# A change to a kernel

A Trainium2 kernel in Tile for eight cores. Each change is traced through the code before it is run; then its result is given, and at the end why.

## The inputs

From the reference program:

~~~python
D_MODEL = 1024
BATCH = 1
SEQ = 256
DEPTH = 2
GRID_W = 64
CTX_LEN = 256
N_BRANCH = 4
BRANCH_WIDTH = 256
POOL_WIDTH = 256
POOL_GROUPS = 4
POOL_GROUP_DIM = POOL_WIDTH // POOL_GROUPS
POOL_WINDOWS = (2, 4, 8, 16)
NA_HEADS = 4
NA_HEAD_DIM = 64
NA_WIDTH = NA_HEADS * NA_HEAD_DIM
NA_ROWS = 8
NA_COLS = 16
DIFF_HEADS = 4
DIFF_HEAD_DIM = 32
DIFF_QK_WIDTH = DIFF_HEADS * 2 * DIFF_HEAD_DIM
DIFF_V_WIDTH = DIFF_HEADS * 2 * DIFF_HEAD_DIM
MLA_HEADS = 4
MLA_NOPE_DIM = 64
MLA_ROPE_DIM = 32
MLA_V_DIM = 64
MLA_Q_RANK = 256
MLA_KV_RANK = 128
FFN_HIDDEN = 2816
N_ADA = 9
ROPE_BASE = 10000.0
Q_BLOCK = 128
NORM_EPS = 1e-6
NEG_INF = -1e30
MIX_SPLITS = (POOL_WIDTH, NA_WIDTH, NA_WIDTH, NA_WIDTH, DIFF_QK_WIDTH, DIFF_QK_WIDTH, DIFF_V_WIDTH, MLA_Q_RANK, MLA_KV_RANK, MLA_ROPE_DIM, N_BRANCH * D_MODEL)
MIX_IN_WIDTH = sum(MIX_SPLITS)
kernel_name = 'hybrid_pool_na_diff_mla_dit_block'
~~~

The reference program's inputs, by name, type and shape, before any split over the cores:

~~~text
x: bfloat16 [1, 256, 1024]
c: bfloat16 [1, 1024]
ctx: bfloat16 [1, 256, 1024]
c_ctx: bfloat16 [1024]
ada_w: bfloat16 [2, 1024, 9216]
ada_b: bfloat16 [2, 9216]
norm_g: bfloat16 [2, 3, 1024]
ffn_w_in: bfloat16 [2, 2, 1024, 5632]
ffn_w_out: bfloat16 [2, 2, 2816, 1024]
mix_w_in: bfloat16 [2, 1024, 6304]
pool_w: bfloat16 [2, 4, 64, 64]
pool_scale: bfloat16 [2, 256]
na_rpb: bfloat16 [2, 4, 15, 31]
diff_lambda: bfloat16 [2, 4, 32]
diff_subln_g: bfloat16 [2, 64]
mla_q_norm_g: bfloat16 [2, 256]
mla_kv_norm_g: bfloat16 [2, 128]
mla_w_qb: bfloat16 [2, 256, 384]
mla_w_kvb: bfloat16 [2, 128, 512]
branch_w_out: bfloat16 [2, 4, 256, 1024]
mix_w_out: bfloat16 [2, 1024, 1024]
final_norm_g: bfloat16 [1024]
~~~

## The kernel

This version passes the check below. Parts that the changes do not touch are left out, as marked.

~~~python
import math
import numpy as np
import ml_dtypes
import concourse.bass as bass
from concourse import mybir
BF = mybir.dt.bfloat16
F16 = mybir.dt.float16
F32 = mybir.dt.float32
I32 = mybir.dt.int32
ACT = mybir.ActivationFunctionType
ALU = mybir.AluOpType
AX = mybir.AxisListType
G8 = [list(range(8))]
ALL = ("core_a", "core_b", "hbm")
HEAD = ("core_b", "hbm")
LAT, CTX, HA, HB = 0, 1, 2, 3
# ... lines 17 to 31 left out
def _constants():
# ... lines 33 to 52 left out
    rope = np.stack([cos, sin], 1)
# ... lines 54 to 68 left out
def kernel(tc, ins, outs):
# ... lines 70 to 77 left out
    pid = nc.partition_id()
    half = pid // 4
    from contextlib import ExitStack
    with ExitStack() as st:
        wp = st.enter_context(tc.sbuf_pool(name="wp", bufs=1))
        ap_ = st.enter_context(tc.sbuf_pool(name="actp", bufs=1))
        pp = st.enter_context(tc.psum_pool(name="pp", bufs=8))
        dp = st.enter_context(tc.tile_pool(name="dp", bufs=1, space=bass.MemoryType.DRAM))
        def ps(shape, dt=F32):
            return pp.tile(shape, dt, tag="ps", name="ps")
# ... lines 88 to 90 left out
        def wload(dst, src, depth=2):
            i = nc.sync.dma_start(out=dst, in_=src)
            if len(chain) >= depth:
                tc.add_manual_dep(i.ins, chain[-depth].ins.name, SYNC, reason="few bulk loads in flight")
            chain.append(i)
            if pacing[0]:
                paced.append(i)
        def pump(k):
            for _ in range(min(k, len(paced))):
                tc.add_manual_dep(paced.pop(0).ins, pe_last[0].ins.name, SYNC, reason="load between exchanges")
        pe_last = [None]
# ... lines 102 to 116 left out
        def ada_src(l, lo, n):
            return ins["ada_w"][l, :, :].rearrange("(k p) n -> p k n", p=128)[:, :, bass.ds(pid * n + lo, n)]
        nc.scalar.dma_start(out=xin[:, 0, :], in_=ins["x"][0, :, :])
        adawA = wp.tile([128, 8, 256], BF, name="adawA")
        wload(adawA[:], ada_src(0, 0, 256))
        nc.scalar.dma_start(out=xin[:, 1, :], in_=ins["ctx"][0, :, :])
        nc.sync.dma_start(out=vecB[0:48, :], in_=ins["norm_g"][:, :, :].rearrange("l s (k p) -> (l s k) p", p=128))
        def load_ffn(l, f, between=None):
            wi = wp.tile([128, 8, 2, 352], BF, name=f"wi{l}{f}", tag="wi", bufs=2)
            src = ins["ffn_w_in"][l, f, :, :].rearrange("(k p) n -> p k n", p=128)
            for ab in range(2):
                for k2 in range(2):
                    wload(wi[:, 4 * k2:4 * k2 + 4, ab, :], src[:, 4 * k2:4 * k2 + 4, bass.ds(pid * 352 + ab * 2816, 352)])
            if between:
                between()
            wo = wp.tile([128, 3, 1024], BF, name=f"wo{l}{f}", tag="wo", bufs=2)
            so = ins["ffn_w_out"][l, f, :, :]
            wload(wo[:, 0:2, :], so[0:256, :].rearrange("(k p) n -> p k n", p=128))
            wload(wo[0:96, 2, :], so[256:352, :])
            return wi, wo
# ... lines 137 to 148 stand in the diff
                wload(kqv[:, :, i, 64:128], w[:, :, bass.ds(hd * 64 + o2, 64)], 3)
            qb = wp.tile([128, 2, 96], BF, name=f"wqb{l}", tag="wqb")
# ... lines 151 to 157 stand in the diff
            pw = wp.tile([64, 64], BF, name=f"wpw{l}", tag="wpw")
            wload(pw[:], ins["pool_w"][l, 0, :, :])
            gt = wp.tile([128, 8, 4, 128], BF, name=f"wg{l}", tag="wg")
            for i in range(4):
                wload(gt[:, :, i, :], w[:, :, bass.ds(pid * 128 + 2208 + 1024 * i, 128)])
            bw = wp.tile([64, 4, 4, 128], BF, name=f"wbw{l}", tag="wbw")
            wload(bw[:].rearrange("d i h n -> d (i h) n"),
                  ins["branch_w_out"][l, :, :, :].rearrange("i (h d) n -> d (i h) n", d=64))
            mo = wp.tile([128, 1024], BF, name=f"wmo{l}", tag="wmo")
            wload(mo[:], ins["mix_w_out"][l, :, :])
            d.update(pw=pw, gt=gt, bw=bw, mo=mo)
        W = {}
        adawB = wp.tile([128, 8, 896], BF, name="adawB", tag="adaw")
        def load_adaB():
            for k in range(0, 8, 2):
                wload(adawB[:, k:k + 2, :], ada_src(0, 2048, 896)[:, k:k + 2, :])
        W["f00"] = load_ffn(0, 0, load_adaB)
# ... lines 175 to 187 left out
        rope = wp.tile([128, 2, 256], F16, name="rope")
        ropeq = wp.tile([128, 2, 128], F16, name="ropeq")
# ... lines 190 to 219 left out
        ones = wp.tile([128, 128], BF, name="ones")
        nc.vector.memset(ones[:], 1.0 / 1024)
        epst = wp.tile([128, 32], BF, name="epst")
# ... lines 223 to 225 left out
        on128 = wp.tile([128, 1], BF, name="on128")
        nc.gpsimd.memset(on128[:], 1.0 / 128)
        on256 = wp.tile([128, 1], BF, name="on256")
# ... lines 229 to 248 left out
        gq = wp.tile([128, 4], F32, name="gq")
        gkv = wp.tile([128, 2], F32, name="gkv")
# ... lines 251 to 282 left out
        def rsqrt(shape, x, key):
            y = ap_.tile(shape, F32, tag=key + "y", name="rsy")
            t = ap_.tile(shape, F32, tag=key + "t", name="rst")
            r = ap_.tile(shape, F32, tag=key + "r", name="rsr")
            def fill():
                if pend:
                    pend.pop(0)()
            nc.vector.tensor_scalar(out=y[:].bitcast(I32), in0=x.bitcast(I32), scalar1=-0.5, scalar2=MAGIC,
                                    op0=ALU.mult, op1=ALU.add)
            fill()
            nc.vector.tensor_tensor(out=t[:], in0=y[:], in1=x, op=ALU.mult)
            fill()
            nc.vector.tensor_tensor(out=t[:], in0=t[:], in1=y[:], op=ALU.mult)
            fill()
            nc.vector.scalar_tensor_tensor(out=t[:], in0=t[:], scalar=RB, in1=t[:], op0=ALU.add, op1=ALU.mult)
            fill()
            nc.vector.scalar_tensor_tensor(out=r[:], in0=t[:], scalar=RA, in1=y[:], op0=ALU.add, op1=ALU.mult)
            return r
# ... lines 301 to 307 left out
        def ada_mm(w, n, key):
# ... lines 309 to 315 left out
            with tc.collective(replica_groups=G8, shared_outs=[every[:]], sems=1, stream="ada") as cc:
                inc = cc.remote_dma_broadcast_einops(every[:], mine[:], remote_sem=cc.sems[0], repeat="R p j s -> S p R j s")
                cc.wait_inc(cc.sems[0], inc, acquire=[every[:]])
# ... lines 319 to 343 left out
        sn = ["lat", "ctx", "lat", "ctx"]
        TK = [32, 32, 16, 16]
        MD = [0, 1, 0, 0]
        def buf(t, name, n, dt, bufs=1):
# ... lines 348 to 350 left out
        def send_part(t, part):
            rv = buf(t, "rv", 64, F16).rearrange("p (r n) -> p r n", r=8)
            with tc.collective(replica_groups=G8, shared_outs=[rv], sems=1, stream=sn[t]) as cc:
                inc = cc.remote_dma_broadcast_einops(rv, part.rearrange("p s k f -> p s (k f)"),
                                                     remote_sem=cc.sems[0], rearrange="R p S f -> S p R f")
                cc.wait_inc(cc.sems[0], inc, acquire=[rv])
# ... lines 357 to 366 left out
        def step_R(t, rv, l, s, loads=0):
            p = ps([128, 8, TK[t]])
            for r in range(8):
                pe_last[0] = nc.tensor.matmul(p[:].rearrange("p k f -> p (k f)"), lhsT=ident, rhs=rv[:, r, :], start=r == 0, stop=r == 7)
            pump(loads)
            hn = buf(t, "h", 8, F32, 2).rearrange("p (k f) -> p k f", k=8)
            nc.vector.tensor_tensor(out=hn, in0=h[t], in1=p[:], op=ALU.add)
            h[t] = hn
            square(t)
            scaled(t, vB[:, 48:56] if l == 2 else mods[l, 3 * s + 1][:, :, MD[t]])
# ... lines 377 to 393 left out
        def step_T(t, l, s):
            return gather_u(t, normed(t, mods[l, 3 * s][:, :, MD[t]]))
        def gather_u(t, xn):
            u = buf(t, "u", 64, F16).rearrange("p (r k f) -> p r k f", r=8, k=8)
            with tc.collective(replica_groups=G8, shared_outs=[u], sems=1, stream=sn[t]) as cc:
                inc = cc.remote_dma_broadcast_einops(u, xn, remote_sem=cc.sems[0], repeat="R p k f -> S p R k f")
                cc.wait_inc(cc.sems[0], inc, acquire=[u])
            return u
        def evac_part(part, ct, p, gate, t):
            g = gate[:, ct, MD[t]:MD[t] + 1]
            dst = part[:, :, ct, :]
            src = p.rearrange("p (s f) -> p s f", s=8)
            if ct & 2:
                nc.scalar.activation(out=dst, in_=src, func=ACT.Copy, scale=g)
            else:
                nc.vector.tensor_scalar(out=dst, in0=src, scalar1=g, scalar2=None, op0=ALU.mult)
        def warmup(n):
            p = ps([128, 512])
            for _ in range(n):
                nc.tensor.matmul(p[:], lhsT=ident, rhs=warmsrc[:], start=True, stop=True)
        def ffn(t, l, f, u):
# ... lines 415 to 436 left out
            gate = mods[l, 6 * f + 2]
            part = buf(t, "part", 64, F16).rearrange("p (s k f) -> p s k f", s=8, k=8)
            for hf in range(2):
                if hf == 0:
                    pa = [ps([128, 2, n]) for _ in range(2)]
                    dst = [pa[0][:, 0, :], pa[0][:, 1, :], pa[1][:, 0, :], pa[1][:, 1, :]]
                    order = [(m, c) for m in range(3) for c in range(4)]
                    first = (0, 2)
                else:
                    pa = [ps([128, 2, n]), ps([128, n]), ps([128, n])]
                    dst = [pa[0][:, 0, :], pa[0][:, 1, :], pa[1][:], pa[2][:]]
                    order = [(m, c) for c in range(4) for m in range(3)]
                    first = (0, 2, 3)
                for m, c in order:
                    mm = 128 if m < 2 else 96
                    ct = hf * 4 + c
                    nc.tensor.matmul(dst[c], lhsT=wo[0:mm, m, ct * 128:(ct + 1) * 128], rhs=hid[0:mm, m, :],
                                     start=m == 0 and c in first, stop=m == 2, skip_group_check=True)
                for c in (0, 2, 1, 3):
                    evac_part(part, hf * 4 + c, dst[c], gate, t)
                if hf == 1:
                    rvs[t] = send_part(t, part)
                yield
# ... lines 460 to 518 stand in the diff
            ta = ap_.tile([128, n], F32, tag=key + "ta", name="ta")
            tb = ap_.tile([128, n], F32, tag=key + "tb", name="tb")
            nc.vector.tensor_tensor(out=ta[64:128], in0=x[64:128], in1=table[64:128, 0, :], op=ALU.mult)
            nc.vector.tensor_tensor(out=tb[64:128], in0=p2[64:128], in1=table[64:128, 1, :], op=ALU.mult)
            nc.vector.tensor_tensor(out=x[64:128], in0=ta[64:128], in1=tb[64:128], op=ALU.add)
        nc_last = [None]
        dve_last = [None]
        def gates(t, l, u, M):
            w = W[f"m{l}"]
            tg = M["tg"] = ap_.tile([128, 4, 256], F32, tag=f"tg{t}", name="tg")
            for i2 in range(2):
                p = ps([128, 2, 256])
                for i in range(2):
                    for k in range(8):
                        nc_last[0] = nc.tensor.matmul(p[:, i, :], lhsT=w["gt"][:, k, i2 * 2 + i, :], rhs=u[:, :, k, :], start=k == 0, stop=k == 7)
                    if i == 0:
# ... lines 535 to 590 stand in the diff
            p2 = ps([96, n])
            nc.tensor.matmul(p2[64:96], lhsT=perm[64:96, 64:96], rhs=x[64:96], start=True, stop=True)
            ta = ap_.tile([128, n], F32, tag=key + "ta", name="ta")
            tb = ap_.tile([128, n], F32, tag=key + "tb", name="tb")
            nc.vector.tensor_tensor(out=ta[64:96], in0=x[64:96], in1=table[64:96, 0, :], op=ALU.mult)
            nc.vector.tensor_tensor(out=tb[64:96], in0=p2[64:96], in1=table[64:96, 1, :], op=ALU.mult)
            nc.vector.tensor_tensor(out=y[64:96], in0=ta[64:96], in1=tb[64:96], op=ALU.add)
        class Softmax:
            def __init__(self, parts, nk, row=None):
                self.nk, self.row = nk, row
                self.p = ps([128, 512])
                for lo, mms in parts:
                    for i, (a, b) in enumerate(mms):
                        nc.tensor.matmul(self.p[:, lo:lo + 256], lhsT=a, rhs=b, start=i == 0, stop=i == len(mms) - 1)
                nm = ap_.tile([128, 1], F32, tag="nm", name="nm", bufs=4)
                nc.vector.reduce_max(out=nm[:], in_=self.p[:, 0:nk], axis=AX.X, negate=True)
                if row is not None:
                    nr = ap_.tile([128, 1], F32, tag="nmr", name="nmr", bufs=4)
                    nc.vector.tensor_tensor(out=nr[:], in0=nm[:], in1=row, op=ALU.mult)
                    nm = nr
                self.P = ap_.tile([128, 512], F16, tag="P", name="P", bufs=4)
                self.sm = ap_.tile([128, 1], F32, tag="sm", name="sm", bufs=4)
                nc.scalar.activation(out=self.P[:, 0:nk], in_=self.p[:, 0:nk], func=ACT.Exp, bias=nm[:],
                                     scale=1.0 if row is None else row, accum_out=self.sm[:])
            def fin(self, factor=None):
                r = ap_.tile([128, 1], F32, tag="rs", name="rs", bufs=4)
                nc.vector.reciprocal(out=r[:], in_=self.sm[:])
                self.d = ap_.tile([128, 128], F16, tag="diag", name="diag", bufs=4)
                if factor is None:
                    nc.vector.tensor_scalar(out=self.d[:], in0=ident16[:], scalar1=r[:], scalar2=None, op0=ALU.mult)
                else:
                    nc.vector.tensor_scalar(out=self.d[:], in0=ident16[:], scalar1=r[:], scalar2=factor, op0=ALU.mult, op1=ALU.mult)
        def pt(Ps, nk, ev):
            n = nk // 128
            p = ps([128, 4, 128])
            for kt in range(n):
                for i, (P, d) in enumerate(Ps):
                    pe_last[0] = nc.tensor.matmul(p[:, kt, :], lhsT=P[:, kt * 128:(kt + 1) * 128], rhs=d[:], start=i == 0, stop=i == len(Ps) - 1)
            PT = ap_.tile([128, 4, 128], F16, tag="PT", name="PT", bufs=3)
            if ev:
                nc.scalar.activation(out=PT[:, 0:n, :], in_=p[:, 0:n, :], func=ACT.Copy)
            else:
                nc.vector.tensor_copy(out=PT[:, 0:n, :], in_=p[:, 0:n, :])
            return PT
        class Attention:
            def __init__(self, t, l, Ms):
# ... lines 637 to 643 stand in the diff
                for i in range(2):
                    nc.tensor.transpose(pu[:, i, :], self.M["upT"][:, i * 128:(i + 1) * 128], ident16[0:64, 0:64])
                self.up = ap_.tile([128, 2, 64], F16, tag="up", name="up")
                nc.vector.tensor_copy(out=self.up[:], in_=pu[:])
            def pool2(self):
                pb = ps([64, 128])
                for i in range(2):
                    nc.tensor.matmul(pb[:], lhsT=self.up[:, i, :], rhs=band[:, i, :], start=i == 0, stop=i == 1)
                self.pl = ap_.tile([64, 128], F16, tag="pl", name="pl")
                nc.vector.tensor_copy(out=self.pl[:], in_=pb[:])
            def pool3(self):
                py = ps([64, 128])
                nc.tensor.matmul(py[:], lhsT=self.w["pw"][:], rhs=self.pl[:], start=True, stop=True)
                nc.vector.tensor_scalar(out=self.y[:, 0, :], in0=py[:], scalar1=vC[0:64, 6 + self.l:7 + self.l], scalar2=None, op0=ALU.mult)
            def scores(self, q, kname, lo, hi, with_bias=False):
                parts = []
                for i, s in enumerate(self.srcs):
                    mms = []
                    if with_bias and s == LAT:
                        mms.append((flip, bias[self.l][:].rearrange("p i j -> p (i j)")))
                    mms.append((q[lo:hi, :], self.Ms[s][kname][lo:hi, :]))
                    parts.append((i * 256, mms))
                return parts
            def vt(self, name, c0, c1):
                return [self.Ms[s][name][:, i, c0:c1] for s in self.srcs for i in range(2)]
            def S(self, job):
                M = self.M
                if job == "na":
                    self.P[job] = Softmax(self.scores(M["qT"], "kT", 0, 64, True), self.nk)
                elif job == "d0":
                    self.P[job] = Softmax(self.scores(M["qT"], "kT", 64, 96), self.nk)
# ... lines 675 to 681 stand in the diff
                self.PT = pt([(self.P[j].P, self.P[j].d) for j in jobs], self.nk, ev)
            def outT(self, vs):
                p = ps([64, 128])
                for kt in range(len(vs)):
                    nc.tensor.matmul(p[:], lhsT=vs[kt], rhs=self.PT[:, kt, :], start=kt == 0, stop=kt == len(vs) - 1)
                return p
            def O(self, job):
                if job == "na":
                    po = self.outT(self.vt("V", 0, 64))
# ... lines 691 to 697 stand in the diff
                    for kt in range(len(vs)):
                        nc.tensor.matmul(po[:], lhsT=self.PT[:, kt, :], rhs=vs[kt], start=kt == 0, stop=kt == len(vs) - 1)
                    junk = ap_.tile([128, 64], F32, tag="junk", name="junk")
                    ss = ap_.tile([128, 1], F32, tag="ss", name="ss")
                    nc.scalar.activation(out=junk[:], in_=po[:], func=ACT.Square, accum_out=ss[:])
                    x = ap_.tile([128, 1], F32, tag="ssx", name="ssx")
                    nc.vector.tensor_scalar(out=x[:], in0=ss[:], scalar1=1.0 / 64, scalar2=1e-6, op0=ALU.mult, op1=ALU.add)
                    r = rsqrt([128, 1], x[:], "rdf")
                    self.on = ap_.tile([128, 64], F16, tag=f"on{self.t}", name="on")
                    nc.vector.tensor_scalar(out=self.on[:], in0=po[:], scalar1=r[:], scalar2=RC, op0=ALU.mult, op1=ALU.mult)
            def post(self):
                pd = ps([64, 128], F16)
                nc.tensor.transpose(pd[:], self.on[:], ident16[:])
# ... lines 711 to 756 stand in the diff
            x = t - HA
            xn = normed(t, None)
            po = [ps([16, 512], F16) for _ in range(2)]
            for k in range(8):
                nc.tensor.transpose(po[k // 4][:, k % 4 * 128:k % 4 * 128 + 128], xn[:, k, :], ident16[:])
            ot = wp.tile([16, 1024], BF, name=f"ot{x}")
            nc.vector.tensor_copy(out=ot[:, 0:512], in_=po[0][:])
            nc.scalar.activation(out=ot[:, 512:1024], in_=po[1][:], func=ACT.Copy)
            fin = wp.tile([128, 1024], BF, name=f"fin{x}")
            with tc.collective(replica_groups=G8, shared_outs=[fin[:]], sems=1, stream=sn[t]) as cc:
                inc = cc.remote_dma_broadcast_einops(fin[:], ot[:], remote_sem=cc.sems[0], repeat="R q f -> S (R q) f")
                cc.wait_inc(cc.sems[0], inc, acquire=[fin[:]])
            nc.sync.dma_start(out=out[0, :, :].rearrange("(r x q) f -> x r q f", x=2, q=16)[x], in_=fin[:])
        u = [None, None]
        enter(LAT)
        square(LAT)
        rL = stats(LAT)
        aev = ada_mm(adawA, 2, "0a")
        pvB = ps([128, 48], BF)
        nc.tensor.transpose(pvB[:], vecB[0:48, :], ident[0:48, 0:48])
        nc.vector.tensor_copy(out=vB[:, 0:48], in_=pvB[:])
        warmup(7)
# ... lines 779 to 791 left out
        def run(g, n=99):
            for _ in range(n):
                if next(g, "end") == "end":
                    return
        for l in range(2):
            last = l == 1
            g = ffn(LAT, l, 0, u[LAT])
            if l == 1:
                run(g, 3)
                step_R(CTX, rvs[CTX], 1, 0, 3)
                run(g, 1)
                u[CTX] = step_T(CTX, 1, 0)
# ... lines 804 to 808 left out
            g = ffn(CTX, l, 0, u[CTX])
            run(g, 3)
            step_R(LAT, rvs[LAT], l, 1, 3)
            run(g, 1)
            u[LAT] = step_T(LAT, l, 1)
            run(g, 2)
            if l == 0:
                small_late()
            run(g)
# ... lines 818 to 872 stand in the diff
            if not last:
# ... lines 874 to 881 stand in the diff
            al.T(["mla"], True)
            if not last:
                ac.S("na")
                ac.pool1()
# ... lines 886 to 919 stand in the diff
            ac.T(["d0", "d1"], False)
            pump(5)
            ac.pool2()
            ac.F("na")
            run(gc, 1)
            ac.O("d")
            ac.T(["na"], True)
            ac.pool3()
            ac.F("mla")
            warmup(2)
            ac.O("na")
            ac.T(["mla"], True)
# ... lines 932 to 939 stand in the diff
            run(zl)
            zc = merge(CTX, l, Ms[1])
            run(zc, 4)
            warmup(3)
            run(zc)
            step_R(LAT, rvs[LAT], l, 2, 3)
            warmup(4)
            u[LAT] = step_T(LAT, l, 2)
            aev = ada_mm(adaw1, 9, "1")
            step_R(CTX, rvs[CTX], l, 2, 3)
            warmup(3)
            g = ffn(LAT, l, 1, u[LAT])
            run(g, 1)
            u[CTX] = step_T(CTX, l, 2)
            run(g)
            ada_fin(1, aev, 9, 0, vB[:, 56:128])
            g = ffn(CTX, l, 1, u[CTX])
            run(g, 3)
            step_R(LAT, rvs[LAT], 1, 0, 3)
            run(g, 1)
            u[LAT] = step_T(LAT, 1, 0)
            run(g)
~~~

## The check

Each version is built for the chip and then run in the instruction-level simulator with its race detector on. The run must end, and the outputs must be finite and agree with the reference within bounds. A version can fail by a data race, a semaphore race, a deadlock, NaN or inf, wrong values, a read of memory that it has not written, or a refusal by the build. The simulator fills memory that was never written with NaN and refuses most reads of bytes that still belong to an earlier tile. Tile gives a tile its slot at its first write; tiles of one tag take their slots in the order in which the code first writes them, while other ready work may be reordered; a deadlock over slots is found when the kernel is built. The race detector takes semaphore waits and drains, with what follows from them, as order. Queue order serves between TensorE's matmuls and transposes, except in the row-tile case below; on another engine it does not order a compute instruction's write after an earlier compute instruction's read, whatever the distance. It also counts as data races, when nothing orders them, two engines on one PSUM bank and 32-partition quadrant, reads included; two matmuls from different row tiles of one tiling mode into one bank and quadrant; and two Pool instructions in which different Q7 cores both read or both write the same 16 partitions, the cores being counted from each operand's start partition. A wait on an engine's compute instruction covers its earlier compute instructions. Most reads of SBUF or PSUM bytes last written under another tensor's name are refused, padding included.

## Change 1, to the kernel above

~~~diff
--- before.py
+++ after.py
@@ -137,12 +137,13 @@
         def load_mix(l, between=None):
             w = ins["mix_w_in"][l, :, :].rearrange("(k p) n -> p k n", p=128)
             hd = pid % 4
-            A = wp.tile([128, 8, 116], BF, name=f"wA{l}", tag="wA")
+            A = wp.tile([128, 8, 128], BF, name=f"wA{l}", tag="wA")
             wload(A[:, :, 0:64], w[:, :, bass.ds(hd * 64, 64)], 4)
-            wload(A[:, :, 64:80], w[:, :, bass.ds(pid * 16 + 1792, 16)], 4)
-            wload(A[:, :, 80:96], w[:, :, bass.ds(pid * 16 + 1920, 16)], 4)
-            wload(A[:, :, 96:112], w[:, :, bass.ds(pid * 16 + 2048, 16)], 4)
-            wload(A[:, :, 112:116], w[:, :, bass.ds(pid * 4 + 2176, 4)], 4)
+            wload(A[:, :, 64:96], w[:, :, 2176:2208], 4)
+            wload(A[:, :, 96:112], w[:, :, bass.ds(pid * 16 + 1792, 16)], 4)
+            wload(A[:, :, 112:128], w[:, :, bass.ds(pid * 16 + 1920, 16)], 4)
+            kvw = wp.tile([128, 8, 128], BF, name=f"wkvw{l}", tag="wkvw")
+            wload(kvw[:], w[:, :, 2048:2176], 4)
             kqv = wp.tile([128, 8, 3, 128], BF, name=f"wkqv{l}", tag="wkqv")
             for i, (o1, o2) in enumerate(((512, 1280), (256, 1024), (768, 1536))):
                 wload(kqv[:, :, i, 0:64], w[:, :, bass.ds(hd * 64 + o1, 64)], 3)
@@ -151,7 +152,7 @@
             wload(qb[:], ins["mla_w_qb"][l, :, :].rearrange("(a p) n -> p a n", a=2), 3)
             kvb = wp.tile([128, 128], BF, name=f"wkvb{l}", tag="wkvb")
             wload(kvb[:], ins["mla_w_kvb"][l, :, :], 3)
-            d = dict(A=A, kqv=kqv, qb=qb, kvb=kvb)
+            d = dict(A=A, kvw=kvw, kqv=kqv, qb=qb, kvb=kvb)
             W[f"m{l}"] = d
             if between:
                 between()
@@ -460,59 +461,69 @@
         rvs = [None] * 4
         def mix_proj(t, l, u, kv_only, M):
             w = W[f"m{l}"]
-            pA = ps([116, 256])
-            for k in range(8):
-                nc.tensor.matmul(pA[:], lhsT=w["A"][:, k, :], rhs=u[:, :, k, :], start=k == 0, stop=k == 7)
-            lt = ap_.tile([52, 256], F16, tag=f"lt{t}", name="lt")
-            nc.scalar.activation(out=lt[:], in_=pA[64:116], func=ACT.Copy)
-            mq = ap_.tile([128, 2, 256], F16, tag=f"mq{t}", name="mq")
-            mkv = ap_.tile([128, 256], F16, tag=f"mkv{t}", name="mkv")
-            kr = ap_.tile([96, 256], F16, tag=f"kr{t}", name="kr")
-            with tc.collective(replica_groups=G8, shared_outs=[mq[:], mkv[:], kr[64:96, :]], sems=1, stream=sn[t]) as cc:
-                inc = 0
+            class P:
+                pass
+            def A():
+                n = 96 if kv_only else 128
+                pA = ps([128, 256])
+                for k in range(8):
+                    nc.tensor.matmul(pA[0:n], lhsT=w["A"][:, k, 0:n], rhs=u[:, :, k, :], start=k == 0, stop=k == 7)
+                if t == LAT:
+                    M["kr"] = ap_.tile([96, 256], F16, tag=f"kr{t}", name="kr")
+                else:
+                    M["km"] = ap_.tile([96, 256], F16, tag=f"km{t}", name="km")
                 if not kv_only:
-                    inc += cc.remote_dma_broadcast_einops(mq[:], lt[0:32, :], remote_sem=cc.sems[0],
-                                                          repeat="R (a p) f -> S (R p) a f", sizes=dict(a=2))
-                inc += cc.remote_dma_broadcast_einops(mkv[:], lt[32:48, :], remote_sem=cc.sems[0], repeat="R p f -> S (R p) f")
-                inc += cc.remote_dma_broadcast_einops(kr[64:96, :], lt[48:52, :], remote_sem=cc.sems[0], repeat="R p f -> S (R p) f")
-                cc.wait_inc(cc.sems[0], inc, acquire=([] if kv_only else [mq[:]]) + [mkv[:], kr[64:96, :]])
-            M["mq"], M["mkv"], M["kr"] = mq, mkv, kr
-            if not kv_only:
-                uh = ap_.tile([128, 8, 128], F16, tag="uh", name="uh")
-                nc.vector.tensor_copy(out=uh[:].rearrange("p k (r f) -> p r k f", f=32), in_=u[:, bass.ds(half * 4, 4), :, :])
-            ua = ap_.tile([128, 8, 256], F16, tag="ua", name="ua")
-            nc.vector.tensor_copy(out=ua[:].rearrange("p k (r f) -> p r k f", f=32), in_=u)
-            if not kv_only:
-                upT = ap_.tile([64, 256], F16, tag=f"upT{t}", name="upT")
-                nc.vector.tensor_copy(out=upT[:], in_=pA[0:64])
-                M["upT"] = upT
-            yield
-            kT = M["kT"] = ap_.tile([128, 256], F16, tag=f"kT{t}", name="kT")
-            pk = ps([128, 256])
-            for k in range(8):
-                pe_last[0] = nc.tensor.matmul(pk[:], lhsT=w["kqv"][:, k, 0, :], rhs=u[:, :, k, :], start=k == 0, stop=k == 7)
-            nc.scalar.activation(out=kT[:], in_=pk[:], func=ACT.Copy)
-            yield
-            if not kv_only:
+                    lt = ap_.tile([32, 256], F16, tag=f"lt{t}", name="lt")
+                    nc.scalar.activation(out=lt[:], in_=pA[96:128], func=ACT.Copy)
+                nc.scalar.activation(out=(M["kr"] if t == LAT else M["km"])[64:96, :], in_=pA[64:96], func=ACT.Copy)
+                if not kv_only:
+                    mq = M["mq"] = ap_.tile([128, 2, 256], F16, tag=f"mq{t}", name="mq")
+                    with tc.collective(replica_groups=G8, shared_outs=[mq[:]], sems=1, stream=sn[t]) as cc:
+                        inc = cc.remote_dma_broadcast_einops(mq[:], lt[:], remote_sem=cc.sems[0],
+                                                             repeat="R (a p) f -> S (R p) a f", sizes=dict(a=2))
+                        cc.wait_inc(cc.sems[0], inc, acquire=[mq[:]])
+                    upT = M["upT"] = ap_.tile([64, 256], F16, tag=f"upT{t}", name="upT")
+                    nc.vector.tensor_copy(out=upT[:], in_=pA[0:64])
+            def copies():
+                if not kv_only:
+                    uh = M["uh"] = ap_.tile([128, 8, 128], F16, tag="uh", name="uh")
+                    nc.vector.tensor_copy(out=uh[:].rearrange("p k (r f) -> p r k f", f=32), in_=u[:, bass.ds(half * 4, 4), :, :])
+                ua = M["ua"] = ap_.tile([128, 8, 256], F16, tag="ua", name="ua")
+                nc.vector.tensor_copy(out=ua[:].rearrange("p k (r f) -> p r k f", f=32), in_=u)
+            def KV():
+                p = ps([128, 256])
+                for k in range(8):
+                    nc.tensor.matmul(p[:], lhsT=w["kvw"][:, k, :], rhs=u[:, :, k, :], start=k == 0, stop=k == 7)
+                kvg = M["kvg"] = ap_.tile([128, 256], F16, tag=f"kvg{t}", name="kvg")
+                sq = M["kvsq"] = ap_.tile([128, 256], BF, tag=f"mkvsq{t}", name="mkvsq")
+                nc.scalar.activation(out=sq[:], in_=p[:], func=ACT.Square)
+                nc.vector.tensor_scalar(out=kvg[:], in0=p[:], scalar1=gkv[:, l:l + 1], scalar2=None, op0=ALU.mult)
+            def K():
+                kT = M["kT"] = ap_.tile([128, 256], F16, tag=f"kT{t}", name="kT")
+                pk = ps([128, 256])
+                for k in range(8):
+                    pe_last[0] = nc.tensor.matmul(pk[:], lhsT=w["kqv"][:, k, 0, :], rhs=u[:, :, k, :], start=k == 0, stop=k == 7)
+                nc.scalar.activation(out=kT[:], in_=pk[:], func=ACT.Copy)
+            def Q():
                 qT = M["qT"] = ap_.tile([128, 128], F16, tag=f"qT{t}", name="qT")
                 pq = ps([128, 128])
                 for k in range(8):
-                    nc.tensor.matmul(pq[:], lhsT=w["kqv"][:, k, 1, :], rhs=uh[:, k, :], start=k == 0, stop=k == 7)
+                    nc.tensor.matmul(pq[:], lhsT=w["kqv"][:, k, 1, :], rhs=M["uh"][:, k, :], start=k == 0, stop=k == 7)
                 nc.scalar.activation(out=qT[:], in_=pq[:], func=ACT.Copy, scale=qscale[:])
-            yield
-            if t == LAT:
-                rotate(kT, rope, 256, "k")
-            yield
-            V = M["V"] = ap_.tile([128, 2, 128], F16, tag=f"V{t}", name="V")
-            pV = ps([128, 2, 128])
-            for i in range(2):
-                for k in range(8):
-                    nc.tensor.matmul(pV[:, i, :], lhsT=ua[:, k, i * 128:(i + 1) * 128], rhs=w["kqv"][:, k, 2, :], start=k == 0, stop=k == 7)
-            nc.scalar.activation(out=V[:], in_=pV[:], func=ACT.Copy)
-            yield
-            if t == LAT:
-                rotate(qT, ropeq, 128, "q")
-            yield
+            def V():
+                V = M["V"] = ap_.tile([128, 2, 128], F16, tag=f"V{t}", name="V")
+                pV = ps([128, 2, 128])
+                for i in range(2):
+                    for k in range(8):
+                        nc.tensor.matmul(pV[:, i, :], lhsT=M["ua"][:, k, i * 128:(i + 1) * 128], rhs=w["kqv"][:, k, 2, :], start=k == 0, stop=k == 7)
+                nc.scalar.activation(out=V[:], in_=pV[:], func=ACT.Copy)
+            def rot_k():
+                rotate(M["kT"], rope, 256, "k")
+            def rot_q():
+                rotate(M["qT"], ropeq, 128, "q")
+            o = P()
+            o.A, o.copies, o.KV, o.K, o.Q, o.V, o.rot_k, o.rot_q = A, copies, KV, K, Q, V, rot_k, rot_q
+            return o
         def rotate(x, table, n, key):
             p2 = ps([128, n])
             nc.tensor.matmul(p2[64:128], lhsT=perm[64:128, 64:128], rhs=x[64:128], start=True, stop=True)
@@ -535,56 +546,51 @@
                         yield
                 nc.scalar.activation(out=tg[:, 2 * i2:2 * i2 + 2, :], in_=p[:], func=ACT.Tanh, scale=0.5)
                 yield
-        def mla(t, l, kv_only, M):
+        def mla_kv(t, l, M):
             w = W[f"m{l}"]
-            mq, mkv, kr = M["mq"], M["mkv"], M["kr"]
-            kvg = ap_.tile([128, 256], F16, tag="kvg", name="kvg")
-            sq = ap_.tile([128, 256], BF, tag="mkvsq", name="mkvsq")
-            nc.scalar.activation(out=sq[:], in_=mkv[:], func=ACT.Square)
-            if not kv_only:
-                mqd = mq[:, :, bass.ds(half * 128, 128)]
-                sq2 = ap_.tile([128, 2, 128], BF, tag="mqsq", name="mqsq")
-                nc.vector.tensor_tensor(out=sq2[:], in0=mqd, in1=mqd, op=ALU.mult)
-            nc.vector.tensor_scalar(out=kvg[:], in0=mkv[:], scalar1=gkv[:, l:l + 1], scalar2=None, op0=ALU.mult)
-            yield
-            n = 2 if kv_only else 3
-            p = ps([128, 3])
-            nc.tensor.matmul(p[:, 0:n], lhsT=ones[:], rhs=epst[:, 0:n], start=True, stop=False, skip_group_check=True)
+            p = ps([128, 2])
+            nc.tensor.matmul(p[:], lhsT=ones[:], rhs=epst[:, 0:2], start=True, stop=False, skip_group_check=True)
             for i in range(2):
-                nc.tensor.matmul(p[:, i:i + 1], lhsT=sq[:, i * 128:(i + 1) * 128], rhs=on128[:], start=False, stop=True, skip_group_check=True)
-            if not kv_only:
-                for a in range(2):
-                    nc.tensor.matmul(p[:, 2:3], lhsT=sq2[:, a, :], rhs=on256[:], start=False, stop=a == 1, skip_group_check=True)
+                nc.tensor.matmul(p[:, i:i + 1], lhsT=M["kvsq"][:, i * 128:(i + 1) * 128], rhs=on128[:], start=False, stop=True, skip_group_check=True)
             pkv = ps([128, 2, 128])
             for i in range(2):
-                nc.tensor.matmul(pkv[:, i, :], lhsT=kvg[:, i * 128:(i + 1) * 128], rhs=w["kvb"][:], start=True, stop=True)
-            r = M["rq"] = rsqrt([128, n], p[:, 0:n], f"rm{t}{n}")
+                nc.tensor.matmul(pkv[:, i, :], lhsT=M["kvg"][:, i * 128:(i + 1) * 128], rhs=w["kvb"][:], start=True, stop=True)
+            r = rsqrt([128, 2], p[:], f"rm{t}")
             kvt = M["kvt"] = ap_.tile([128, 2, 128], F16, tag=f"kvt{t}", name="kvt")
             for i in range(2):
                 nc.scalar.activation(out=kvt[:, i, :], in_=pkv[:, i, :], func=ACT.Copy, scale=r[:, i:i + 1])
-            if not kv_only:
-                xq = ap_.tile([128, 2, 128], F16, tag="xq", name="xq")
-                for a in range(2):
-                    nc.vector.tensor_scalar(out=xq[:, a, :], in0=mq[:, a, bass.ds(half * 128, 128)],
-                                            scalar1=gq[:, 2 * l + a:2 * l + a + 1], scalar2=None, op0=ALU.mult)
             yield
-            if not kv_only:
-                qm = M["qm"] = ap_.tile([96, 128], F16, tag=f"qm{t}", name="qm")
-                pq = ps([96, 128])
-                for a in range(2):
-                    nc.tensor.matmul(pq[:], lhsT=w["qb"][:, a, :], rhs=xq[:, a, :], start=a == 0, stop=a == 1)
-                nc.scalar.activation(out=qm[:], in_=pq[:], func=ACT.Copy)
-            km = M["km"] = ap_.tile([96, 256], F16, tag=f"km{t}", name="km")
-            if t == CTX:
-                nc.vector.tensor_copy(out=km[64:96], in_=kr[64:96])
-            else:
-                rotate32(kr, km, rope, 256, "k")
-            yield
+            if t == LAT:
+                km = M["km"] = ap_.tile([96, 256], F16, tag=f"km{t}", name="km")
+                rotate32(M["kr"], km, rope, 256, "k")
             pk = ps([64, 256], F16)
             for i in range(2):
                 nc.tensor.transpose(pk[:, i * 128:(i + 1) * 128], kvt[:, i, 0:64], ident16[:])
-            nc.scalar.activation(out=km[0:64], in_=pk[:], func=ACT.Copy)
-            if not kv_only and t == LAT:
+            nc.scalar.activation(out=M["km"][0:64], in_=pk[:], func=ACT.Copy)
+            yield
+        def mla_q(t, l, M):
+            w = W[f"m{l}"]
+            mq = M["mq"]
+            mqd = mq[:, :, bass.ds(half * 128, 128)]
+            sq2 = ap_.tile([128, 2, 128], BF, tag="mqsq", name="mqsq")
+            nc.scalar.activation(out=sq2[:], in_=mqd, func=ACT.Square)
+            xq = ap_.tile([128, 2, 128], F16, tag="xq", name="xq")
+            for a in range(2):
+                nc.vector.tensor_scalar(out=xq[:, a, :], in0=mq[:, a, bass.ds(half * 128, 128)],
+                                        scalar1=gq[:, 2 * l + a:2 * l + a + 1], scalar2=None, op0=ALU.mult)
+            yield
+            p = ps([128, 1])
+            nc.tensor.matmul(p[:], lhsT=ones[:], rhs=epst[:, 0:1], start=True, stop=False, skip_group_check=True)
+            for a in range(2):
+                nc.tensor.matmul(p[:], lhsT=sq2[:, a, :], rhs=on256[:], start=False, stop=a == 1, skip_group_check=True)
+            qm = M["qm"] = ap_.tile([96, 128], F16, tag=f"qm{t}", name="qm")
+            pq = ps([96, 128])
+            for a in range(2):
+                nc.tensor.matmul(pq[:], lhsT=w["qb"][:, a, :], rhs=xq[:, a, :], start=a == 0, stop=a == 1)
+            nc.scalar.activation(out=qm[:], in_=pq[:], func=ACT.Copy)
+            M["rq"] = rsqrt([128, 1], p[:], f"rq{t}")
+            yield
+            if t == LAT:
                 rotate32(qm, qm, ropeq, 128, "q")
             yield
         def rotate32(x, y, table, n, key):
@@ -637,7 +643,8 @@
                 self.t, self.l, self.Ms, self.M, self.w = t, l, Ms, Ms[t], W[f"m{l}"]
                 self.srcs = [LAT, CTX] if t == LAT else [CTX]
                 self.nk = 256 * len(self.srcs)
-                self.y = ap_.tile([64, 4, 128], F16, tag=f"y{t}", name="y")
+                self.y = ap_.tile([64, 3, 128], F16, tag=f"y{t}", name="y")
+                self.ym = ap_.tile([64, 128], F16, tag=f"ym{t}", name="ym")
                 self.P = {}
             def pool1(self):
                 pu = ps([128, 2, 64], F16)
@@ -675,7 +682,7 @@
                 elif job == "d1":
                     self.P[job] = Softmax(self.scores(M["qT"], "kT", 96, 128), self.nk)
                 else:
-                    self.P[job] = Softmax(self.scores(M["qm"], "km", 0, 96), self.nk, M["rq"][:, 2:3])
+                    self.P[job] = Softmax(self.scores(M["qm"], "km", 0, 96), self.nk, M["rq"][:])
             def F(self, job):
                 self.P[job].fin(neglam[:, self.l:self.l + 1] if job == "d1" else None)
             def T(self, jobs, ev):
@@ -691,7 +698,7 @@
                     nc.vector.tensor_copy(out=self.y[:, 1, :], in_=po[:])
                 elif job == "mla":
                     po = self.outT(self.vt("kvt", 64, 128))
-                    nc.vector.tensor_copy(out=self.y[:, 3, :], in_=po[:])
+                    nc.vector.tensor_copy(out=self.ym[:], in_=po[:])
                 else:
                     vs = self.vt("V", 64, 128)
                     po = ps([128, 64])
@@ -711,46 +718,70 @@
                 nc.vector.tensor_scalar(out=self.y[:, 2, :], in0=pd[:], scalar1=subg[:, self.l:self.l + 1], scalar2=None, op0=ALU.mult)
             def send(self):
                 t = self.t
-                ys = ap_.tile([64, 8, 4, 128], F16, tag=f"ys{t}", name="ys", bufs=1)
+                ys = ap_.tile([64, 8, 3, 128], F16, tag=f"ys{t}", name="ys", bufs=1)
                 with tc.collective(replica_groups=G8, shared_outs=[ys[:]], sems=1, stream=sn[t]) as cc:
                     inc = cc.remote_dma_broadcast_einops(ys[:], self.y[:], remote_sem=cc.sems[0], repeat="R d b q -> S d R b q")
                     cc.wait_inc(cc.sems[0], inc, acquire=[ys[:]])
                 self.M["ys"] = ys
+            def send_mla(self):
+                t = self.t
+                ys = ap_.tile([64, 8, 128], F16, tag=f"ysm{t}", name="ysm", bufs=1)
+                with tc.collective(replica_groups=G8, shared_outs=[ys[:]], sems=1, stream=sn[t]) as cc:
+                    inc = cc.remote_dma_broadcast_einops(ys[:], self.ym[:], remote_sem=cc.sems[0], repeat="R d q -> S d R q")
+                    cc.wait_inc(cc.sems[0], inc, acquire=[ys[:]])
+                self.M["ysm"] = ys
         def merge(t, l, M):
             w = W[f"m{l}"]
             f0 = 16 if t == HB else 0
             fs = slice(f0, f0 + TK[t])
             n = 8 * TK[t]
             ys = M["ys"][:].rearrange("d g b (r f) -> d g b r f", f=32)
+            ysm = M["ysm"][:].rearrange("d g (r f) -> d g r f", f=32)
             tg = M["tg"][:].rearrange("p b (r f) -> p b r f", f=32)
             gate = mods[l, 5]
+            early = t >= HA
             acc = None
+            def proj(x, start, stop):
+                for ct in order:
+                    nc.tensor.matmul(dst[ct], lhsT=w["mo"][:, ct * 128:(ct + 1) * 128], rhs=x,
+                                     start=start and ct in first, stop=stop, skip_group_check=True)
             for i in range(4):
                 p = ps([128, 8, TK[t]])
                 for hh in range(4):
-                    nc.tensor.matmul(p[:].rearrange("p r f -> p (r f)"), lhsT=w["bw"][:, i, hh, :],
-                                     rhs=ys[:, hh:hh + 5:4, i, :, fs], start=hh == 0, stop=hh == 3)
-                z = ap_.tile([128, 256], F32, tag="z", name="z", bufs=3)[:, 0:n]
+                    rhs = ys[:, hh:hh + 5:4, i, :, fs] if i < 3 else ysm[:, hh:hh + 5:4, :, fs]
+                    nc.tensor.matmul(p[:].rearrange("p r f -> p (r f)"), lhsT=w["bw"][:, i, hh, :], rhs=rhs, start=hh == 0, stop=hh == 3)
+                last_z = early and i == 3
+                z = ap_.tile([128, 256], F16 if last_z else F32, tag="z16" if last_z else "z", name="z", bufs=2 if last_z else 3)[:, 0:n]
                 nc.vector.scalar_tensor_tensor(out=z.rearrange("p (r f) -> p r f", r=8), in0=tg[:, i, :, fs], scalar=1.0, in1=p[:],
                                                op0=ALU.add, op1=ALU.mult)
                 if acc is None:
                     acc = z
-                else:
-                    if i == 3:
+                elif not last_z:
+                    if i == (2 if early else 3):
                         nz = ap_.tile([128, 256], F16, tag="mrg", name="mrg")[:, 0:n]
                     else:
                         nz = ap_.tile([128, 256], F32, tag="zacc", name="zacc", bufs=2)[:, 0:n]
                     nc.vector.tensor_tensor(out=nz, in0=acc, in1=z, op=ALU.add)
                     acc = nz
+                if early and i == 2:
+                    pq = [ps([128, 2, n]) for _ in range(4)]
+                    dst = [pq[ct // 2][:, ct % 2, :] for ct in range(8)]
+                    order, first = (0, 2, 1, 3, 4, 6, 5, 7), (0, 2, 4, 6)
+                    proj(acc, True, False)
                 yield
             part = buf(t, "part", 64, F16).rearrange("p (s k f) -> p s k f", s=8, k=8)
-            for c4 in range(2):
-                pq = [ps([128, 2, n]) for _ in range(2)]
-                for c in range(4):
-                    ct = c4 * 4 + c
-                    nc.tensor.matmul(pq[c // 2][:, c % 2, :], lhsT=w["mo"][:, ct * 128:(ct + 1) * 128], rhs=acc, start=True, stop=True)
-                for c in (0, 2, 1, 3):
-                    evac_part(part, c4 * 4 + c, pq[c // 2][:, c % 2, :], gate, t)
+            if early:
+                proj(z, False, True)
+                for ct in order:
+                    evac_part(part, ct, dst[ct], gate, t)
+            else:
+                for c4 in range(2):
+                    pq = [ps([128, 2, n]) for _ in range(2)]
+                    for c in range(4):
+                        ct = c4 * 4 + c
+                        nc.tensor.matmul(pq[c // 2][:, c % 2, :], lhsT=w["mo"][:, ct * 128:(ct + 1) * 128], rhs=acc, start=True, stop=True)
+                    for c in (0, 2, 1, 3):
+                        evac_part(part, c4 * 4 + c, pq[c // 2][:, c % 2, :], gate, t)
             rvs[t] = send_part(t, part)
             yield
         def final(t):
@@ -818,55 +849,58 @@
             Ms = [{}, {}]
             pl = mix_proj(LAT, l, u[LAT], False, Ms[0])
             gl = gates(LAT, l, u[LAT], Ms[0])
-            run(pl, 5)
+            pl.A()
+            pl.copies()
+            pl.K()
+            pl.Q()
+            pl.rot_k()
             step_R(CTX, rvs[CTX], l, 1)
+            pl.KV()
+            u[CTX] = step_T(CTX, l, 1)
+            pl.V()
             run(gl, 1)
-            u[CTX] = step_T(CTX, l, 1)
-            run(pl)
+            pl.rot_q()
+            kl, ql = mla_kv(LAT, l, Ms[0]), mla_q(LAT, l, Ms[0])
+            al = Attention(LAT, l, Ms)
+            run(kl, 1)
             run(gl, 1)
-            ml = mla(LAT, l, False, Ms[0])
-            al = Attention(LAT, l, Ms)
-            run(ml, 1)
+            run(ql, 1)
             al.pool1()
-            warmup(2)
-            run(ml, 1)
-            run(gl, 1)
+            run(kl, 1)
+            run(ql, 1)
             al.pool2()
             if not last:
                 small_later()
             run(gl, 1)
+            run(ql)
+            al.pool3()
             pc = mix_proj(CTX, l, u[CTX], last, Ms[1])
-            run(pc, 1)
-            run(ml, 1)
-            al.pool3()
-            run(pc, 1)
+            pc.KV()
+            pc.K()
             pump(8 if l == 0 else 6)
-            run(ml)
-            mc = mla(CTX, l, last, Ms[1])
+            kc = mla_kv(CTX, l, Ms[1])
+            run(kc, 1)
+            al.S("d0")
+            pc.A()
+            al.S("d1")
+            pc.copies()
+            al.S("na")
+            run(kc, 1)
+            al.F("d0")
+            al.F("d1")
+            pc.V()
+            al.S("mla")
+            al.T(["d0", "d1"], False)
+            pump(4)
             if not last:
+                run(gl)
                 gc = gates(CTX, l, u[CTX], Ms[1])
                 ac = Attention(CTX, l, Ms)
-            al.S("d0")
-            run(pc, 1)
-            run(mc, 1)
-            al.S("d1")
-            warmup(2)
-            run(pc, 1)
-            run(mc, 1)
-            al.S("na")
-            warmup(2)
-            run(mc, 1)
-            al.F("d0")
-            al.F("d1")
-            run(pc)
-            run(mc)
-            al.T(["d0", "d1"], False)
-            pump(4)
-            al.S("mla")
-            if not last:
+                qc = mla_q(CTX, l, Ms[1])
+                pc.Q()
                 run(gc, 1)
             else:
-                warmup(3)
+                run(gl)
             al.F("na")
             al.O("d")
             al.T(["na"], True)
@@ -874,8 +908,6 @@
                 ac.S("d0")
                 run(gc, 1)
                 ac.S("d1")
-            else:
-                warmup(3)
             al.F("mla")
             al.O("na")
             warmup(2)
@@ -886,34 +918,37 @@
             else:
                 warmup(2)
             al.post()
+            al.send()
             if not last:
                 ac.F("d0")
                 ac.F("d1")
             al.O("mla")
-            al.send()
+            al.send_mla()
+            if not last:
+                run(qc)
             if last:
-                warmup(6)
+                warmup(3)
                 gA, gB = (merge(t, l, Ms[0]) for t in (HA, HB))
                 for t in (HA, HB):
                     h[t] = h[LAT][:, :, 16 * (t - HA):16 * (t - HA) + 16]
                 run(gA)
+                run(gB, 4)
+                step_R(HA, rvs[HA], l, 2)
                 run(gB)
-                step_R(HA, rvs[HA], l, 2)
-                warmup(4)
                 uA = step_T(HA, l, 2)
                 step_R(HB, rvs[HB], l, 2)
-                warmup(4)
+                warmup(2)
                 uB = step_T(HB, l, 2)
-                warmup(4)
+                warmup(2)
                 run(ffn(HA, l, 1, uA))
                 g = ffn(HB, l, 1, uB)
                 run(g, 5)
                 step_R(HA, rvs[HA], 2, 0)
                 run(g)
                 final(HA)
-                warmup(7)
+                warmup(1)
                 step_R(HB, rvs[HB], 2, 0)
-                warmup(4)
+                warmup(2)
                 final(HB)
                 break
             ac.S("mla")
@@ -932,8 +967,9 @@
             pump(3)
             run(gc, 1)
             ac.post()
+            ac.send()
             ac.O("mla")
-            ac.send()
+            ac.send_mla()
             zl = merge(LAT, l, Ms[0])
             run(zl, 4)
             warmup(3)
~~~

### Trace

1. The diff, hunk by hunk.
 - `load_mix`: `A` goes from 116 to 128 columns in four loads, and a new `kvw` [128,8,128] (tag `wkvw`, one slot) takes one load.
 - `d`: gains `kvw`.
 - `mix_proj`: becomes an object of closures. The collective carries only `mq`, KV is computed whole on each core, and the CTX rope rows go straight to `km[64:96]`.
 - `mla`: split into `mla_kv` and `mla_q`, with rsqrt keys `rm{t}` and `rq{t}`.
 - `Attention`: `y` has three branches, `ym` is new, and the mla row is `M["rq"][:]`.
 - `send`/`send_mla`: two collectives, into `ys` [64,8,3,128] and `ysm` [64,8,128].
 - `merge`: for HA and HB the first three branches are projected into four held PSUM tiles and the fourth is accumulated.
 - Main loop: the call order is changed.

2. Weight columns. The prefix sums of `MIX_SPLITS` are 256, 512, 768, 1024, 1280, 1536, 1792, 2048, 2176, 2208. So mla q is 1792:2048, kv 2048:2176 and rope 2176:2208. `A` holds pool at 0:64, rope at 64:96, and the two q slices at 96:112 and 112:128. `lt` copies `pA[96:128]`, so its row a*16+p is slice a. `"R (a p) f -> S (R p) a f"` with a=2 puts column 1792+128a+16R+p at partition 16R+p, index a. `wload(qb[:], ...rearrange("(a p) n -> p a n", a=2), 3)` has the same layout. `mkv` row 16R+p was column 2048+16R+p, which is row 16R+p of the new `p` in `KV`. Values agree.

3. Does the paced-load count move? The old form issued five loads for `A`. The new one issues four plus one for `kvw`, again five, so each `pump` releases the same positions. Could the sync queue then wait on itself? The layer-1 `wA` load needs `pc.A()` of layer 0, now after `al.S("d0")`; the `wkvw` load needs `pc.KV()`, which is before the pump. `pc.A()` reads `u[CTX]` and layer-0 weights whose loads were issued earlier. The `kqv` loads need `pc.K`, `pc.V` and `pc.Q`, none of which reads a layer-1 load. Where `load_mix(1)` is called is left out. The printed dependencies form no cycle.

4. `A()` operands. With kv_only, n=96: the matmul writes `pA[0:96]` and the only read is `pA[64:96]`. Otherwise rows 0:64, 64:96 and 96:128 are read after a 128-row write. Starts 0, 64 and 96 are quadrant boundaries. ScalarE and VectorE both read that one bank, in different quadrants, and Tile serialises two engines on one tile's bank. In `KV()`, `Square` and `tensor_scalar` both read all of `p`. That would be a collision as the Trainium skill's PSUM page gives it, reads included, but it is one tile, so the same tracking orders them.

5. Who writes `km` and `kr` before the reads? For LAT, `A()` writes `kr[64:96]`, and the second stage of `kl` rotates it into a fresh `km[64:96]` and then copies into `km[0:64]`. For CTX, `pc.A()` writes `km[64:96]`. The first `run(kc, 1)` precedes `pc.A()` but touches only `kvsq`, `kvg`, `kvt` and PSUM. The second follows `pc.A()` and fills `M["km"][0:64]`. `al.S("mla")`, reading `[0:96]` of both, comes after it. In layer 1 the kv_only branch still makes CTX `km`. No unwritten row is read.

6. Other names in order. `pl.copies` precedes `pl.Q` and `pl.V`; `pc.copies` precedes `pc.V` and `pc.Q`. `uh` and `ua` have one slot each, and the LAT readers are written before the CTX writers. `kT` of CTX exists from `pc.K()` before `al.S("d0")`. `rot_q` runs before any score. `run(ql)` sets `M["rq"]` and finishes the rotation before `al.S("mla")`; `run(qc)` does so for CTX before `ac.S("mla")`. In the last layer `qc`, `pc.Q` and `ac` are not used.

7. `mla_kv` accumulation. The eps matmul starts columns 0:2 of its bank; each column then adds its `on128` matmul with `start=False`. `mla_q` does so on one column with two `on256` matmuls. No second start falls in those banks. The `sq2` activation reads `mq` at `bass.ds(half * 128, 128)`: a register offset on ScalarE instead of VectorE. Is that legal? Source and output are both SBUF, and a read offset has no written-dtype rule. `half` comes from the core id and already serves both VectorE and, through `pid`, the sync queue. How the builder gives it to ScalarE is not printed; this stays a small risk.

8. Softmax slots, four for `P`, `sm` and `diag`. LAT writes d0, d1, na, mla: all four. `al.F` of d0 and d1 and `al.T(["d0", "d1"], False)` precede `ac.S("d0")`, the fifth `P`. `ac.S("d1")` takes d1's slot. `ac.S("na")` follows `al.T(["na"], True)`, and `ac.S("mla")` follows `al.T(["mla"], True)`. Each reuse has its release earlier in the code. No slot cycle.

9. `gates` stage counts. A `yield` inside `if i == 0` and one after the Tanh make four stages. `gl` is stepped three times and then drained by `run(gl)` in both branches. Between steps 3 and 4 it holds one PSUM tile of eight, and the tiles between are consumed as the code goes. `gc` keeps its four steps. `tg` is complete before the merges.

10. `send` early. `y` index 0 is written by `pool3`, 1 by `O("na")` and 2 by `post`. `al.send()` follows `al.post()`, and `al.pool3()` and `al.O("na")` are earlier. The CTX order is the same. `O("mla")` uses the PT of `T(["mla"])`, since `post` does not replace `self.PT`. `ym` is whole before `send_mla`. Two collectives sit back to back on one stream, each with its own context and semaphore and a separate destination, and every core runs the same order. No count is shared between them in the printed lines.

11. `merge`, early path, n = 128. At i=2, `pq` is four tiles [128,2,128] fp32, 1 KiB used of each bank. `first` is (0,2,4,6) and order (0,2,1,3,4,6,5,7): in every bank the even column tile starts before the odd one. The odd tile finds its bits clear and overwrites, as the PSUM page of the Trainium skill says for flags 0. `proj(z, False, True)` then finds the bits set and adds. Nothing else starts in those banks while they are held.
 The sum is acc(0..2) in F16 plus z in F16, both times `mo`: the old total within rounding. `z` at the fourth trip is the `z16` tile and survives the yield as a local. `mrg` has one slot: A's is read by `proj(acc, True, False)` before B's is written.

12. PSUM during the interleave. `run(gA)` evacuates its four tiles. `run(gB, 4)` stops with four held. `step_R(HA, ...)` adds one tile and `square` perhaps more; four are free, and `gB` finishes without needing any of them back. HA's exchange was sent in `run(gA)` by all cores, so its wait can be met before `gB` sends.

13. Views of `ysm`: `hh:hh + 5:4` gives g = hh and hh+4, four r of 32, then `fs`: 2*4*TK columns, equal to `8*TK`. Same shape as the `ys` case, whose branch index 0..2 fits the new three.

14. Space. `wA` grows by 192 bytes, `wkvw` adds 2048 and `z16` 1024; `kvg` and `mkvsq` per stream add 1024 together while the two `mkv` tiles give back 1024. `y`/`ym` and `ys`/`ysm` balance, and CTX `kr` gives back 512. Growth is about 3 KiB; the total cannot be formed from the printed lines.

15. Weighing. The riskiest new accesses are the held accumulation in `merge`, closed by `start=start and ct in first` with that order, and CTX `km` built in two places, closed by the second `run(kc, 1)` standing after `pc.A()`. What remains open is the ScalarE register offset and unseen load placement. No fault was found, and the forecast is a pass.

Verdict before the run: it passes the check (chance of passing: 79 in 100).

### Result

The version passed the check.

## Why change 1 passed

A near version read memory that it had not written, or went out of bounds:

~~~text
concourse.bass_interp.WorkerFailure: Worker process crashed during simulation: 1 (exit code 1), 2 (exit code 1), 3 (exit code 1), 4 (exit code 1), 5 (exit code 1), 6 (exit code 1), 7 (exit code 1), 8 (exit code 1)
Worker 1 raised RuntimeError: Attempt to read data for sbuf tensor tg_1212 (id: 207) accessed memory that's uninitialized
(The other workers' errors are in this exception's `raised`, and on stderr.)
~~~

From that version to this one:

~~~diff
--- before.py
+++ after.py
@@ -899,4 +899,5 @@
                 qc = mla_q(CTX, l, Ms[1])
                 pc.Q()
+                run(gc, 1)
             else:
                 run(gl)
~~~

The easiest place to break is the number of times `gc` is stepped. `gates` is a generator with two `yield`s in each of two trips, four stages. The second `nc.scalar.activation(out=tg[:, 2 * i2:2 * i2 + 2, :], ...)`, which writes `tg[:, 2:4]`, is reached only in the fourth. CTX's `gc` is never drained by a bare `run(gc)`. It gets single steps after `pc.Q()`, after `ac.S("d0")`, after `ac.F("na")` and after `pump(3)`: exactly four, so `tg` is whole before `merge(CTX, l, Ms[1])` reads `tg[:, i, :, fs]`.

The near version differs only by lacking the `run(gc, 1)` after `pc.Q()`. Three steps leave the second Tanh unissued, and the merge at i=2 reads a half nobody wrote. The run says `tg_1212` "accessed memory that's uninitialized"; the message names no stream, but likely this is CTX's `tg`, since LAT's `gl` is stepped three times and then drained by `run(gl)` in both branches. The rule comes from the code (a generator emits only what it is advanced to) and from the message, which enforces that most reads, this one of `tg` among them, need an earlier write.

On a chip. No chip run of this version is shown, and a pass in the simulator leaves that open.

The trace in hindsight. The forecast was right. Step 9 decided it: four stages, three steps plus a drain for `gl`, four for `gc`. Step 5 is false in "touches only `kvsq`, `kvg`, `kvt` and PSUM": that stage also reads `ones`, `epst`, `on128` and `kvb` and writes the rsqrt tiles; `km` is still untouched. Step 6 is false in "`run(ql)` sets `M["rq"]`": the second `run(ql, 1)` sets it, and `run(ql)` only does the rotation; for CTX `run(qc)` sets it, but `mla_q` rotates only for LAT, so there is no rotation to finish. Steps 3 and 14 rested on left-out lines, the place of the layer-1 load and the space total; the pass settles both for the build, and for the simulator the ScalarE register offset left open in step 7.

To carry over. When a change reorders a kernel whose stages are generators stepped by hand, count the yields and the steps in every branch, and check that the stage writing the last slice of a tile is issued before that tile is read.
